# A change to a kernel

A Trainium2 kernel in raw Bass. Each change is traced through the code before it is run; then its result is given, and at the end why.

## The inputs

From the reference program:

~~~python
D_MODEL = 1024
BATCH = 1
SEQ = 256
DEPTH = 2
CTX_LEN = 256
GRID_W = 64
NORM_EPS = 1e-6
HY_WIDTH = 1024
HY_SHORT = 3
HY_EMB = 33
HY_BANDS = (HY_EMB - 1) // 2
HY_HIDDEN = 64
HY_TARGET = 1e-2
HY_SHORT_DECAY_PCT = 0.3
HY_LONG_DECAY_PCT = 1.5
ATT_HEADS = 8
ATT_KV_HEADS = 2
HEAD_DIM = 128
ATT_WIDTH = ATT_HEADS * HEAD_DIM
Q_BLOCK = 128
ROPE_THETA = 10000.0
EVEN_MIX = HY_WIDTH + ATT_WIDTH
EVEN_SPLITS = (3 * HY_WIDTH, HY_WIDTH, ATT_WIDTH, ATT_KV_HEADS * HEAD_DIM, ATT_KV_HEADS * HEAD_DIM, ATT_WIDTH)
EVEN_IN = sum(EVEN_SPLITS)
ML_HEADS = 8
ML_QK = 128
ML_V = 256
ML_WIDTH = ML_HEADS * ML_V
ML_CHUNK = 64
ML_SHORT = 3
ODD_SPLITS = (ML_HEADS * ML_QK, ML_HEADS * ML_QK, ML_WIDTH, ML_WIDTH, ML_WIDTH, 4 * ML_HEADS)
ODD_IN = sum(ODD_SPLITS)
N_EVEN = (DEPTH + 1) // 2
N_ODD = DEPTH // 2
MLA_HEADS = 8
MLA_Q_RANK = 256
MLA_KV_RANK = 128
MLA_NOPE = 64
MLA_ROPE = 32
MLA_V = 64
MOBA_HEADS = 8
MOBA_HEAD_DIM = 64
MOBA_BLOCK = 256
MOBA_TOPK = 3
RET_HEADS = 4
def setup_inputs(seed=0):
    out = dict(first_inputs(seed))
    for name, value in second_inputs(seed + 1).items():
        if name != "x":
            out[name + "_2"] = value
    return out
def setup_inputs(seed=0):
    import zlib
    import numpy as np
    out = dict(_drawn_inputs(seed))
    spreads = {}
    factors = {'g_post': 2.942,
     'e_conv_b': 4.243,
     'e_filt_freq': 6.403,
     'e_q_norm': 8.0,
     'e_k_norm': 8.0,
     'o_conv_b': 8.0,
     'o_head_norm': 3.843,
     'attn_norm_2': 3.288,
     'mla_q_norm_2': 8.0,
     'mla_kv_norm_2': 6.817,
     'ret_gn_w_2': 8.0,
     'ret_gn_b_2': 8.0,
     'final_norm_2': 7.47,
     'mlp_norm_2': 8.0}
    for name, (base, spread) in spreads.items():
        noise = np.random.default_rng([zlib.crc32(name.encode()), seed]).standard_normal(out[name].shape)
        drawn = base * np.exp(spread * noise) if base else spread * noise
        out[name] = jnp.asarray(drawn.astype(out[name].dtype))
    for name, factor in factors.items():
        out[name] = (out[name] * factor).astype(out[name].dtype)
    return out
~~~

## The kernel

This version passes the check below. Parts that the changes do not touch are left out, as marked.

~~~python
from contextlib import ExitStack, contextmanager
import math
import numpy as np
import concourse.bass as bass
from concourse import mybir
ALU = mybir.AluOpType
ACT = mybir.ActivationFunctionType
AX = mybir.AxisListType
F32 = mybir.dt.float32
F32R = mybir.dt.float32r
P = 128
D = 1024
KC = D // P
SEQ = 256
NT = 2 * SEQ // P
LT = SEQ // P
DEPTH = 2
EPS = 1e-6
# ... lines 19 to 25 left out
MLA_Q, MLA_KV, MLA_R, MLA_N = 256, 128, 32, 64
# ... lines 27 to 29 left out
BANK = 512
# ... lines 31 to 48 left out
class Chain:
    def __init__(self, sem):
        self.sem, self.n = sem, 0
    def __call__(self, eng, ins):
        self.n += 1
        ins.then_inc(self.sem, 1)
        eng.wait_ge(self.sem, self.n)
class Core:
    def __init__(self, nc, a, ctx):
        self.nc, self.a, self.ctx = nc, a, ctx
        sb = lambda name, shape: ctx.enter_context(nc.sbuf_tensor(name, shape, F32))
        self.x = sb("x_res", [P, NT, D])
        self.hT = sb("hT", [P, KC, 2 * SEQ])
        self.ring = sb("weights", [P, Stream.RAW, 2048])
        self.cols = sb("cols", [P, NCOL])
# ... lines 64 to 69 stand in the diff
        self.tables_in, self.tables_n = keep("tables_in"), 0
        self.stored = keep("result_stored")
        self.dve_chain = Chain(keep("dve_step"))
# ... lines 73 to 76 left out
    def lasting(self, name):
        return self.ctx.enter_context(self.nc.semaphore(name))
# ... lines 79 to 81 left out
    def sem(self, name):
        s = self.fresh[1].enter_context(self.nc.semaphore(name))
        self.fresh[0].append(s)
        return s
    @contextmanager
    def phase(self):
        old, self.old = self.old, self.fresh
        self.fresh = ([], ExitStack())
        with self.nc.Block() as block:
            if old[0]:
                @block.gpsimd
                def _(pool):
# ... lines 94 to 98 left out
        at = COL_AT[name] + i
        return self.cols[:, at:at + n]
class Split:
    def __init__(self, nc, c, name, shape):
        self.nc = nc
        self.lead = c.enter_context(nc.sbuf_tensor(name + "_lead", shape, F32R))
        self.rest = c.enter_context(nc.sbuf_tensor(name + "_rest", shape, F32R))
# ... lines 106 to 109 left out
    def parts(self, at):
        return self.lead[at], self.rest[at]
class Joined(Split):
    def __init__(self, nc, c, name, shape):
        self.nc = nc
        self.pair = c.enter_context(nc.sbuf_tensor(name + "_pair", [shape[0], 2] + shape[1:], F32R))
        self.lead, self.rest = self.pair[:, 0], self.pair[:, 1]
# ... lines 117 to 123 left out
        mm = nc.tensor.matmul(out, l, r, start=start and i == 0, stop=stop and i == 2)
    return mm
def weight_stream(a):
# ... lines 127 to 146 left out
    def rows(name, w):
# ... lines 148 to 155 left out
    chunks = [(0, 4), (0, 5), (1, 0), (1, 1), (1, 2), (1, 3)]
# ... lines 157 to 172 left out
    for h, at in ((early, 0), (early, 1), (len(halves), 0), (len(halves), 1)):
# ... lines 174 to 206 left out
        self.core = core
# ... lines 208 to 215 left out
        for u, (h, _, _, _, _) in enumerate(self.units):
# ... lines 217 to 219 left out
        self.steps, self.before, self.signalled, self.held = {}, [0], 0, {}
# ... lines 221 to 241 left out
        h, at, k, n, _ = self.units[u]
        return self.slot(h)[:, at:at + k * n]
    def at(self, u):
        _, _, k, n, _ = self.units[u]
# ... lines 246 to 260 left out
        _, _, k, _, _ = self.units[u]
# ... lines 262 to 266 left out
        at = next(steps, None)
# ... lines 268 to 272 left out
        at = next(now[2], None)
# ... lines 274 to 296 left out
    def __init__(self, core, denses, raws=(), prime=None, offsets=(0.02, 0.3, 0.5), late=None, floor=None):
        self.core, self.raws, self.prime, self.offsets = core, raws, prime, offsets
        late = late or (len(core.stream.units), 0)
        self.uses = sorted((u, at + (late[1] if u >= late[0] else 0)) for d in denses for it in d.items for u, at in zip(it.units, it.at))
        if floor:
            self.uses = [(u, max(at, floor[1]) if u >= floor[0] else at) for u, at in self.uses]
        self.vector, self.scalar, self.sync = (self.rests,), (self.leads,), (self.loads,)
# ... lines 304 to 308 left out
        for u, at in self.uses:
            yield w.split_no[u] + w.BUF - 1, at
    def leads(self, act):
        for i, at in self.ahead():
# ... lines 313 to 315 left out
        for i, at in self.ahead():
# ... lines 317 to 319 left out
        w, free = self.core.stream, []
        for i, at in self.ahead():
# ... lines 322 to 328 left out
        for h, at, sem, value in sorted(free, key=lambda z: z[0]):
# ... lines 330 to 334 left out
    def __init__(self, units, at, groups, src, act=None, dve=None, k0=0, ready=None, ready_k=None, first=0, joined=False):
        self.units, self.at, self.groups, self.src, self.act, self.dve, self.k0, self.ready = units, at, groups, src, act, dve, k0, ready
        self.ready_k, self.first, self.joined = ready_k, first, joined
# ... lines 338 to 346 left out
    def __init__(self, core, tag, items, banks, free=None, outs_ready=None, prior=None):
        self.core, self.items, self.banks, self.free, self.outs_ready, self.prior = core, items, banks, free, outs_ready, prior
# ... lines 349 to 422 left out
    def outs(self):
        n = 0
        for it in self.items:
            G = len(it.groups)
            span = it.at[-1] - it.at[-2]
            for g, group in enumerate(it.groups):
                yield n, it, g, self.core.ps[:, self.banks[n % len(self.banks)], 0:(group[3] - group[2]) * (2 if it.joined else 1)], it.at[-2] - (span * (G - it.first) / G if g < it.first else 0) + span * (g + 1) / G + 0.1
                n += 1
    def act_outs(self, act):
        for n, it, g, src, at in self.outs():
# ... lines 433 to 439 left out
        for n, it, g, src, at in self.outs():
# ... lines 441 to 448 left out
class Turned(Stage):
    def __init__(self, core, tag, at, gain, into, scratch, rec, banks, added=None, squared=False, x_in=None, free=None, second=None):
        self.second = second
        self.squared, self.x_in, self.free = squared, x_in, free
        self.core, self.t0, self.gain, self.into, self.scratch, self.rec, self.banks, self.added = core, at, gain, into, scratch, rec, banks, added
        s = lambda n: core.sem(tag + n)
        self.x_ready, self.squares, self.meaned, self.rooted = s("x_ready"), s("squares"), s("meaned"), s("rooted")
        self.rec_ready, self.turned, self.lead_out, self.ready = s("rec_ready"), s("turned"), s("lead_out"), s("h_ready")
        self.tensor, self.vector, self.scalar = (self.turn,), (self.adds, self.stats, self.rests), (self.roots, self.leads)
# ... lines 458 to 471 left out
        core, nc, st = self.core, self.core.nc, self.scratch
# ... lines 473 to 503 left out
        nc, ps, x = self.core.nc, self.core.ps, self.core.x
# ... lines 505 to 525 left out
    def rests(self, dve):
# ... lines 527 to 543 left out
class Turn(Stage):
    def __init__(self, core, tag, blocks, times, banks, act=None, dve=None, ready=None, free=None, lags=(0.3, 0.6)):
        self.core, self.blocks, self.times, self.banks, self.act, self.dve, self.lags = core, blocks, times, banks, act, dve, lags
        self.ready, self.free = ready, free
        self.turned, self.act_out, self.dve_out = core.sem(tag + "turned"), core.sem(tag + "act_out"), core.sem(tag + "dve_out")
# ... lines 549 to 563 left out
    def bank(self, n, w):
        i = self.blocks[n][0]
        return self.core.ps[0:i.shape[1], self.banks[n % len(self.banks)], 0:w]
    def turns(self, pe):
        nc, ps = self.core.nc, self.core.ps
        for n, ins in enumerate(self.blocks):
# ... lines 570 to 581 left out
        for n, ins in enumerate(self.blocks):
# ... lines 583 to 586 left out
    def dve_outs(self, dve):
        for n, ins in enumerate(self.blocks):
            if self.way[n][1]:
# ... lines 590 to 593 left out
                self.dve(n)(dve, self.bank(n, len(ins) * ins[0].shape[0])).then_inc(self.dve_out, 1)
def row_bcast(a, name):
    at, n = ROW_AT[name]
    return a["rows"][at:at + n].partition_broadcast(P)
class FirstRoom:
    def __init__(self, core):
        nc, flat = core.nc, lambda z: z.rearrange("p a b -> p (a b)")
        sb = lambda s, name, shape: s.enter_context(nc.sbuf_tensor(name, shape, F32))
        with ExitStack() as c:
# ... lines 603 to 605 left out
            self.qk = sb(c, "e_qk", [P, 5120])
            self.qT = sb(c, "e_qT", [P, HEADS + KVH, 2 * SEQ])
            self.cond = sb(c, "cond", [P, KC, 32])
# ... lines 609 to 615 stand in the diff
        self.heads = self.qk[:].rearrange("p (t n) -> p t n", t=NT)
class Filter(Stage):
    STEP = math.pi / (2 * SEQ)
    def __init__(self, core, room, banks, layers_at, taps_at, times, sums_at, last_at):
        self.core, self.room, self.banks, self.layers_at, self.taps_at, self.times, self.sums_at, self.last_at = core, room, banks, layers_at, taps_at, times, sums_at, last_at
        self.order = [z[1:] for z in sorted([(at, 0, n) for n, at in enumerate(taps_at)] + [(at, 1, n) for n, at in enumerate(times)])]
        s = lambda n: core.sem("hy_" + n)
        self.small_in, self.filter_in, self.dft_in = s("small_in"), s("filter_in"), s("dft_in")
        self.dense, self.arg_ready, self.sined, self.filt_out = s("dense"), s("arg_ready"), s("sined"), s("filt_out")
        self.absd, self.F_done, self.F_out, self.summed, self.done, self.tabled = s("absd"), s("F_done"), s("F_out"), s("summed"), s("done"), s("tabled")
# ... lines 626 to 633 left out
        self.filt = room.hs.rearrange("p (t d) -> p t d", t=4)
# ... lines 635 to 641 left out
    def fetch(self, eng):
# ... lines 643 to 646 left out
        for i in range(2):
            rows = dft[i * SEQ:(i + 1) * SEQ, :].rearrange("(p e) n -> p (e n)", e=2).rearrange("p (q n) -> p q n", q=4)
# ... lines 649 to 652 left out
        nc, ps = self.core.nc, self.core.ps
# ... lines 654 to 667 left out
    def bank(self, way, n):
        return self.core.ps[:, self.banks[self.order.index((way, n)) % len(self.banks)], :]
    def taps(self, pe):
# ... lines 671 to 680 left out
        core, nc, hd, link = self.core, self.core.nc, self.hd, self.core.dve_chain
# ... lines 682 to 697 left out
        nc, link, T, h = self.core.nc, self.core.dve_chain, self.room.tabs, self.half
# ... lines 699 to 742 left out
        nc, link, z = self.core.nc, self.core.dve_chain, self.absf
# ... lines 744 to 761 left out
    def sums(self, pe):
# ... lines 763 to 772 left out
    def outs(self, dve):
        for n, j, f in self.pieces():
            yield self.times[n] + 1.2
            dve.wait_ge(self.F_done, n + 1)
            self.core.nc.vector.tensor_copy(self.room.F[:, f, j * BANK:(j + 1) * BANK], self.bank(1, n)).then_inc(self.F_out, 1)
    def norms(self, dve):
        yield self.sums_at[1] + 0.8
        dve.wait_ge(self.summed, 1)
        self.core.nc.vector.reciprocal(self.snorm, self.core.ps[:, 5, 0:KC]).then_inc(self.done, 1)
    def ends(self, dve):
        nc, F, link = self.core.nc, self.room.F, self.core.dve_chain
# ... lines 784 to 790 left out
class Mods(Stage):
    def __init__(self, core, tag, room, chunks, units, at, rows, banks, spread_bank, ready, free, lags=(0.3, 0.65, 1.0), by_dve=(), turn_at=None):
        self.core, self.room, self.chunks, self.units, self.at = core, room, chunks, units, at
        self.rows, self.banks, self.spread_bank, self.ready, self.free = rows, banks, spread_bank, ready, free
        self.lags, self.by_dve = lags, by_dve
        self.turn_at = turn_at or [at[2 * i + 1] + lags[1] for i in range(len(chunks))]
# ... lines 797 to 803 stand in the diff
        B = len(self.banks)
        for n, u in enumerate(self.units):
# ... lines 806 to 809 left out
            if r == 0 and i >= B:
                pe.wait_ge(self.rows_out, i - B + 1)
# ... lines 812 to 816 left out
    def copies(self, act):
        w = self.core.stream
        for i in range(len(self.chunks)):
            if i not in self.by_dve:
                yield self.at[2 * i + 1] + self.lags[0]
                act.wait_ge(w.chunk, w.done_at(self.units[2 * i + 1]))
                if i >= len(self.rows):
                    act.wait_ge(self.spread, i - len(self.rows) + 1)
                self.core.nc.scalar.activation(self.rows[i % len(self.rows)], self.core.ps[:, self.banks[i % len(self.banks)], :], ACT.Copy).then_inc(self.rows_out, 1)
    def dve_copies(self, dve):
        w = self.core.stream
        for i in self.by_dve:
            yield self.at[2 * i + 1] + self.lags[0]
            dve.wait_ge(w.chunk, w.done_at(self.units[2 * i + 1]))
# ... lines 831 to 873 stand in the diff
                    nc.vector.tensor_tensor(core.mod[:, l, 0, ks, s], m[:, 0, ks, s], core.col(f"b_sh{l}", n, 4), ALU.add)
# ... lines 875 to 894 stand in the diff
        yield -60
        self.filt.fetch_small(sp)
        self.filt.fetch(sp)
        for h in range(Stream.RAW):
            core.stream.load(sp, h)
        for i, (name, at) in enumerate((("x", 0), ("ctx", LT))):
            sp.dma_start(core.x[:, at:at + LT, :], a[name][0].rearrange("(t p) d -> p t d", p=P)).then_inc(self.x_in[i], 16)
    def begin(self, act):
        core, a = self.core, self.core.a
        yield -60
        act.dma_start(core.cols[:], a["cols"]).then_inc(self.consts, 16)
        act.dma_start(core.ident[:], a["ident"]).then_inc(self.consts, 16)
        act.wait_ge(self.consts, 32)
    def busy(self, pe):
        for at, n in self.idle:
            yield at
            for _ in range(n):
                self.core.nc.tensor.matmul(self.core.ps[:, 7, 0:P], self.core.ident[:], self.core.ident[:], start=True, stop=True)
    def constants(self, eng):
        yield -60
        eng.wait_ge(self.consts, 32)
    def zeros(self, pool):
        yield -60
        self.core.nc.gpsimd.memset(self.room.cond[:], 0.0).then_inc(self.cond_ready, 1)
    def conds(self, act):
        yield -55
# ... lines 921 to 936 stand in the diff
            yield -16.0 + 0.05 * t
            act.wait_ge(self.x_in[t // LT], 16)
# ... lines 939 to 943 left out
    def norms(self, dve):
        core, nc = self.core, self.core.nc
        yield -14.95
        dve.wait_ge(self.squares, 1)
        nc.vector.tensor_scalar(self.mean, self.ssq, 1.0 / D, EPS, ALU.mult, ALU.add).then_inc(self.meaned, 1)
# ... lines 949 to 953 left out
    def turns(self, pe):
        nc, ps, x = self.core.nc, self.core.ps, self.core.x
# ... lines 956 to 964 left out
    def leads(self, act):
        nc, ps, mod = self.core.nc, self.core.ps, self.core.mod
# ... lines 967 to 976 left out
    def rests(self, dve):
        core, h = self.core, self.room.h
# ... lines 979 to 985 left out
class Rotary(Stage):
    def __init__(self, core, room, dense, kv_done, q_done, at):
        self.core, self.room, self.dense, self.kv_done, self.q_done, self.at = core, room, dense, kv_done, q_done, at
        s = lambda n: core.sem("ro_" + n)
        self.tabs_in, self.folded, self.squared, self.summed = core.lasting("rope_in"), s("folded"), s("squared"), s("summed")
        self.meaned, self.rooted, self.ready, self.scales = s("meaned"), s("rooted"), s("ready"), s("scales")
        st = core.small
        self.ssq, self.root, self.rec = (st[:, 16 + 40 * i:56 + 40 * i] for i in range(3))
        self.qs, self.nqs = st[:, 136:168], st[:, 168:200]
# ... lines 995 to 998 left out
        self.done = 0
# ... lines 1000 to 1031 left out
        for i, lo, heads, when in self.pieces():
# ... lines 1033 to 1044 left out
        for i, lo, heads, when in self.pieces():
# ... lines 1046 to 1054 left out
        for i, lo, heads, when in self.pieces():
# ... lines 1056 to 1059 left out
        core, nc, r, link = self.core, self.core.nc, self.room, self.core.dve_chain
        for i, lo, heads, when in self.pieces():
# ... lines 1062 to 1091 left out
        self.core, self.room, self.rotary, self.banks, self.start, self.step, self.out_of = core, room, rotary, banks, start, step, out_of
# ... lines 1093 to 1095 left out
        self.turned, self.probT_ready, self.valued, self.out_done = s("turned"), s("probT_ready"), s("valued"), s("out_done")
# ... lines 1097 to 1112 left out
        for j, at in self.times(0):
# ... lines 1114 to 1121 left out
        nc, ps = self.core.nc, self.core.ps
        for j, at in self.times(0.4):
# ... lines 1124 to 1129 left out
        nc, ps = self.core.nc, self.core.ps
        for j, at in self.times(0.8):
# ... lines 1132 to 1140 left out
        for j, at in self.times(1.3):
# ... lines 1142 to 1147 left out
        nc, ps = self.core.nc, self.core.ps
        for j, at in self.times(1.8):
# ... lines 1150 to 1157 left out
        nc, ps = self.core.nc, self.core.ps
        for j, at in self.times(2.1):
# ... lines 1160 to 1166 left out
        nc, ps = self.core.nc, self.core.ps
        for j, at in self.times(2.7):
# ... lines 1169 to 1178 left out
    def outs(self, dve):
        for j, at in self.times(3.1):
            yield at
            dve.wait_ge(self.valued, j + 1)
            n, t = self.jobs[j]
            o = self.out_of(n)[:, t * P:(t + 1) * P]
            self.core.nc.vector.tensor_tensor(o, self.core.ps[:, self.banks[3], 0:P], o, ALU.mult).then_inc(self.out_done, 1)
def side_taps(core, dve, dst, src, w0, w2):
    nc = core.nc
    S = dst.shape[1] // SEQ
    d, u = (z.rearrange("p (s t) -> p s t", s=S) for z in (dst, src))
    core.dve_chain(dve, nc.vector.scalar_tensor_tensor(out=d[:, :, 1:], in0=u[:, :, :SEQ - 1], scalar=w0,
                                                       in1=d[:, :, 1:], op0=ALU.mult, op1=ALU.add))
    return nc.vector.scalar_tensor_tensor(out=d[:, :, :SEQ - 1], in0=u[:, :, 1:], scalar=w2,
                                          in1=d[:, :, :SEQ - 1], op0=ALU.mult, op1=ALU.add)
class LongConv(Stage):
# ... lines 1195 to 1278 left out
    def products(self, dve):
        nc, X, T2 = self.core.nc, self.X, self.T2
        Y = [self.Y[:, i, :] for i in range(4)]
        for r, (s, j) in enumerate(self.rounds):
            F = [self.room.F[:, i, j * BANK:(j + 1) * BANK] for i in (0, 2, 4, 1)]
# ... lines 1284 to 1304 left out
    def folds(self, dve):
        Y = self.Y
# ... lines 1307 to 1351 left out
    def __init__(self, split):
        self.split = split
# ... lines 1354 to 1356 left out
    def __init__(self, core, tag, source, split, units, at, ahead, free):
        self.core, self.source, self.split, self.units, self.at, self.ahead, self.free = core, source, split, units, at, ahead, free
        self.lead_out, self.ready = core.sem(tag + "lead_out"), core.sem(tag + "ready")
        self.scalar, self.vector = (self.leads,), (self.rests,)
# ... lines 1361 to 1376 left out
    def __init__(self, core, tag, dense, tiles, gate_of, st, junk, tmp, places, x_in=None, by_pool=(), parts=1):
        self.core, self.dense, self.tiles, self.gate_of, self.junk, self.tmp, self.places, self.x_in = core, dense, tiles, gate_of, junk, tmp, places, x_in
        self.by_pool, self.parts = by_pool, parts
        self.ssq, self.mean, self.root, self.rec = (st[:, tiles * i:tiles * (i + 1)] for i in range(4))
        s = lambda n: core.sem(tag + n)
        self.squared, self.meaned, self.rooted, self.read, self.x_ready = s("squared"), s("meaned"), s("rooted"), s("read"), s("x_ready")
        self.vector, self.scalar, self.gpsimd = (self.means, self.products, self.adds), (self.squares, self.roots), (self.pool_adds,)
# ... lines 1384 to 1442 left out
class OddNorm(Stage):
    def __init__(self, core, residual, h, xn, h32, st, places, turn_at):
        self.core, self.residual, self.h, self.xn, self.h32, self.places, self.turn_at = core, residual, h, xn, h32, places, turn_at
        self.ssq, self.mean, self.root, self.rec = (st[:, 4 * i:4 * i + 4] for i in range(4))
        s = lambda n: core.sem("on_" + n)
        self.squared, self.meaned, self.rooted, self.scaled = s("squared"), s("meaned"), s("rooted"), s("scaled")
        self.turned, self.h_out, self.ready = s("turned"), s("h_out"), s("ready")
        self.tensor, self.vector, self.scalar = (self.turns,), (self.means, self.norms, self.rests), (self.stats, self.roots, self.context_norms, self.leads)
# ... lines 1451 to 1486 left out
    def turns(self, pe):
# ... lines 1488 to 1498 left out
    def leads(self, act):
# ... lines 1500 to 1507 left out
    def rests(self, dve):
# ... lines 1509 to 1518 left out
def even_layer(core, room):
# ... lines 1520 to 1524 left out
    filt = Filter(core, r, (0, 1, 2, 3), (-24.9, -23.4), [-21.9, -21.6, -21.3, -21.0, -18.7, -18.4, -16.2, -15.9], [-20.0, -17.5, -14.0, -12.4, -8.6, -5.7, -4.1, -2.2], (-13.6, 1.1), 15.4)
# ... lines 1526 to 1554 left out
    def x_turned(eng):
        eng.wait_ge(enter.turned, KC)
        eng.wait_ge(filt.filt_out, 8)
    dense = Dense(core, "e_in_", items, (0, 1, 2, 3), outs_ready=x_turned, prior=filt.wait_last)
    raws = [first["e_q2"] + 2 * n for n in range(4)] + [first["e_gatt"] + 2 * n for n in range(8)]
    def second_free(pe):
        pe.wait_ge(mods0.rows_out, 4)
# ... lines 1562 to 1580 stand in the diff
            eng.wait_ge(dense.dve_read, 2 * i + 2)
        return wait
    rotary = Rotary(core, r, dense, (8.0, done(0)), ((16.0, done(1)), (24.0, done(2))), 4.0)
    rotary.others_first = lambda pool: pool.wait_ge(mods0.rows_out, 4)
    order = [8, 9] + list(range(8))
    def take_head(n):
        h, gain = order[n], rotary.gcol[:, n < 2:(n < 2) + 1]
        def by_act(act, src):
            nc.scalar.activation(r.qT[:, h, 0:SEQ], src[:, 0:SEQ], ACT.Copy)
            return nc.scalar.activation(r.qT[:, h, SEQ:2 * SEQ], src[:, SEQ:2 * SEQ], ACT.Identity, scale=gain)
        def by_dve(dve, src):
            nc.vector.tensor_copy(r.qT[:, h, 0:SEQ], src[:, 0:SEQ])
            return nc.vector.tensor_scalar(r.qT[:, h, SEQ:2 * SEQ], src[:, SEQ:2 * SEQ], gain, None, ALU.mult)
        return by_act, by_dve
    blocks = [[r.heads[:, t, h * DH:(h + 1) * DH] for t in range(NT)] for h in order]
    head_turn = Turn(core, "ht_", blocks, [18.0, 18.8] + [23.5 + 0.8 * n for n in range(4)] + [30.6 + 0.4 * n for n in range(4)], (6,),
# ... lines 1597 to 1603 stand in the diff
        def act_out(n):
            def out(act, src):
                if after_scores:
# ... lines 1607 to 1610 left out
                return nc.scalar.activation(dst(n), src, ACT.Identity, scale=col("e_cw1", ch), bias=col("e_cb", ch))
# ... lines 1612 to 1630 left out
    X = [z[:, i * BANK:(i + 1) * BANK] for z in (r.F[:, 3, :], r.qk[:, 4096:5120]) for i in range(2)]
# ... lines 1632 to 1639 left out
    def gate_out(n):
# ... lines 1641 to 1649 left out
    x_in = core.sem("x_in_again")
    def reload(act):
# ... lines 1652 to 1655 left out
    D = 64.0
# ... lines 1657 to 1668 left out
    source = SourceSplit(core, "eo_", lambda b: core.hT[:, b, :] if b < KC else x0T[:, b - KC, :], r.h, where["units"], where["at"], 4.0, source_free)
    dense = Dense(core, "e_out_", [Item(**where, groups=[("tokens", t, j * BANK, (j + 1) * BANK) for t in range(NT) for j in range(2)],
                                        src=Rolling(r.h), ready=source.wait_ready, first=4)], range(8), prior=banks_free)
    odd = OddRoom(core)
    st = core.small
    res = Residual(core, "er_", dense, NT, [0, 0, 1, 1], st[:, 0:16], r.qk[:, 2048:3072], (r.qk[:, 3072:4096], r.qk[:, 4096:5120]),
# ... lines 1675 to 1681 stand in the diff
        act.wait_ge(conds, 1)
        for s, name in enumerate(("c", "c_ctx")):
            nc.scalar.activation(r.cond[:, :, s], col(name, 0, KC), ACT.Silu).then_inc(conds, 1)
    def fetch_gate(pool):
# ... lines 1686 to 1701 stand in the diff
        self.split, self.first = split, first
    def lead(self, n):
# ... lines 1704 to 1707 left out
    def parts(self, at):
        lead, rest = self.split.parts(at)
        return lead, self.first[at] if at[1] < 8 else rest
class OddRoom:
    def __init__(self, core):
# ... lines 1713 to 1761 left out
class MlstmGates(Stage):
    def __init__(self, core, odd, at, banks):
        self.core, self.odd, self.at, self.banks = core, odd, at, banks
        s = lambda n: core.sem("mg_" + n)
        self.fetched, self.masked, self.zeroed, self.split = core.lasting("gate_weights_in"), core.lasting("masks_in"), s("zeroed"), s("split")
        self.products, self.logged, self.abs_ready, self.cum_ready = s("products"), s("logged"), s("abs_ready"), s("cum_ready")
        self.turned, self.done = s("turned"), s("done")
        self.tot = core.small[0:40, 80:82]
        self.tensor, self.vector, self.scalar, self.gpsimd = (self.sums, self.turn), (self.splits, self.chain), (self.leads, self.logs), (self.fetch,)
# ... lines 1771 to 1782 left out
    def leads(self, act):
# ... lines 1784 to 1851 left out
    def __init__(self, core, odd, gates, dense, taps_done, banks, starts, step):
        self.core, self.odd, self.gates, self.dense, self.taps_done, self.banks, self.starts, self.step = core, odd, gates, dense, taps_done, banks, starts, step
        s = lambda n: core.sem("ml_" + n)
        self.spread_in = [core.lasting(f"spread_in{i}") for i in range(2)]
        self.negmax, self.decayed, self.floored, self.scored = s("negmax"), s("decayed"), s("floored"), s("scored")
        self.mixed, self.turned, self.WT_ready, self.valued, self.out_done, self.squared = s("mixed"), s("turned"), s("WT_ready"), s("valued"), s("out_done"), s("squared")
        self.tensor = (self.scores, self.turns, self.values)
        self.vector, self.scalar, self.gpsimd = (self.maxima, self.mixes, self.outs), (self.decays, self.copies, self.squares), (self.spreads,)
# ... lines 1860 to 1977 left out
    def __init__(self, core, odd, heads, dense, starts):
        self.core, self.odd, self.heads, self.dense, self.starts = core, odd, heads, dense, starts
        s = lambda n: core.sem("hn_" + n)
        self.gain_in, self.gained, self.meaned, self.rooted, self.scaled = core.lasting("head_gain_in"), s("gained"), s("meaned"), s("rooted"), s("scaled")
        self.vector, self.scalar, self.gpsimd = (self.gains, self.means, self.scales), (self.roots,), (self.fetch,)
# ... lines 1983 to 2025 left out
def odd_layer(core, odd):
    nc, a, ps, first, col = core.nc, core.a, core.ps, core.stream.first, core.col
    gates = MlstmGates(core, odd, 2.1, (4, 5, 6))
# ... lines 2029 to 2032 left out
        def free(eng):
            if i >= 2 and g < 2:
                eng.wait_ge(heads.valued, 4 * (i - 1))
# ... lines 2036 to 2045 left out
    for i in range(4):
        at, cs = 16.0 * i, slice(i * BANK, (i + 1) * BANK)
# ... lines 2048 to 2056 left out
    def taps(act):
# ... lines 2058 to 2062 left out
    norm = HeadNorm(core, odd, heads, dense, [at + 8.6 for at in starts])
    norm.free = lambda pool: pool.wait_ge(gates.turned, 1)
    hs = odd.o_gate
    blocks = [[hs[:, t, k * P:(k + 1) * P] for k in (2 * h, 2 * h + 1) for t in range(LT)] for h in range(ML_H)]
    hsT = odd.out_src
    def turn_ready(pe, n):
        pe.wait_ge(norm.scaled, 2 * n + 2)
        if n < 4:
            pe.wait_ge(heads.valued, 12)
    turn = Turn(core, "od_t_", blocks, [57.0, 58.2, 59.4, 60.6, 63.2, 63.9, 70.0, 76.0], (5,),
# ... lines 2073 to 2077 left out
    out = Dense(core, "o_out_", [Item(**where, groups=[("tokens", t, j * BANK, (j + 1) * BANK) for t in range(LT) for j in range(2)], src=hsT,
                                      ready=lambda pe, q: pe.wait_ge(turn.dve_out, q // 2 + 1), first=2)], (0, 1, 2, 3), prior=lambda pe, n: dense.wait_read(pe, 28 + n))
    at = where["at"][-1]
# ... lines 2081 to 2087 stand in the diff
    def __init__(self, stages, denses, heads, residual, at):
        self.stages, self.denses, self.heads, self.residual, self.at = stages, denses, heads, residual, at
    def tables_free(self, pool):
# ... lines 2091 to 2095 left out
    def turn_free(self, pe):
        self.turned.wait_all(pe)
# ... lines 2098 to 2112 left out
class CausalAttention(Stage):
    N0, N1 = P, 3 * P
    def __init__(self, core, tag, heads, scale, mask, prob, probT, stat, banks, start, step, ready, free):
# ... lines 2116 to 2126 left out
    def scores(self, pe):
        nc, ps = self.core.nc, self.core.ps
        for j, at in self.times(0):
# ... lines 2130 to 2135 left out
            q, k, _, _ = self.heads[j]
# ... lines 2137 to 2162 left out
    def turns(self, pe):
# ... lines 2164 to 2207 left out
    def __init__(self, core, tag, rT, rv, decay, sc, out, banks, start, step, ready, free, decay_ready):
        self.decay_ready = decay_ready
        self.core, self.rT, self.rv, self.decay, self.sc, self.out = core, rT, rv, decay, sc, out
        self.banks, self.start, self.step, self.ready, self.free = banks, start, step, ready, free
        s = lambda n: core.sem(tag + n)
        self.scored, self.decayed, self.valued, self.out_done = s("scored"), s("decayed"), s("valued"), s("out_done")
        self.tensor, self.vector = (self.scores, self.values), (self.decays, self.outs)
# ... lines 2215 to 2253 left out
    def outs(self, dve):
        nc, ps = self.core.nc, self.core.ps
        for j, at in self.times(1.5):
            yield at
            dve.wait_ge(self.valued, j + 1)
            src = ps[:, self.banks[2], 0:2 * RET_V].rearrange("p (t d) -> p t d", t=LT)
            nc.vector.tensor_copy(self.out(j), src).then_inc(self.out_done, 1)
    def wait_all(self, eng):
        eng.wait_ge(self.out_done, RET_H)
class Program(Stage):
    def __init__(self, tensor=(), vector=(), scalar=(), gpsimd=(), sync=()):
        self.tensor, self.vector, self.scalar, self.gpsimd, self.sync = tensor, vector, scalar, gpsimd, sync
class Part:
    def __init__(self, lead, rest):
        self.lead, self.rest = lead, rest
# ... lines 2269 to 2322 left out
def second_layer(core, room, result, l, added, odd_end):
# ... lines 2324 to 2543 left out
    def gn_affine(pool):
# ... lines 2545 to 2550 left out
        step = lambda t, z, op: nc.gpsimd.tensor_tensor(ret_out[:, t, :], ret_out[:, t, :], z, op)
# ... lines 2552 to 2674 left out
    def __init__(self, core, room, product_at, banks, times, out, at):
        self.core, self.room, self.product_at, self.banks, self.by, self.result, self.at = core, room, product_at, banks, times, out, at
        s = lambda n: core.sem("f_" + n)
        self.x_ready, self.squared, self.meaned, self.rooted, self.gained, self.ready = s("x_ready"), s("squared"), s("meaned"), s("rooted"), s("gained"), s("ready")
        st = core.small
        self.ssq, self.part, self.mean, self.root, self.rec = st[:, 24:28], st[:, 28:30], st[:, 30:32], st[:, 32:34], st[:, 34:36]
        self.vector, self.scalar, self.sync = (self.adds, self.means, self.gains, self.scales), (self.squares, self.roots), (self.stores,)
# ... lines 2682 to 2855 left out
~~~

## The check

Each version is built for the chip and then run in the instruction-level simulator with its race detector on. The run must end, and the outputs must be finite and agree with the reference within bounds. A version can fail by a data race, a semaphore race, a deadlock, NaN or inf, wrong values, a read of memory that it has not written, or a refusal by the build. The simulator fills memory that was never written with NaN and refuses most reads of bytes that still belong to an earlier tile. The race detector takes semaphore waits and drains, with what follows from them, as order. Queue order serves between TensorE's matmuls and transposes, except in the row-tile case below; on another engine it does not order a compute instruction's write after an earlier compute instruction's read, whatever the distance. It also counts as data races, when nothing orders them, two engines on one PSUM bank and 32-partition quadrant, reads included; two matmuls from different row tiles of one tiling mode into one bank and quadrant; and two Pool instructions in which different Q7 cores both read or both write the same 16 partitions, the cores being counted from each operand's start partition. A wait on an engine's compute instruction covers its earlier compute instructions. Most reads of SBUF or PSUM bytes last written under another tensor's name are refused, padding included.

## Change 1, to the kernel above

~~~diff
--- before.py
+++ after.py
@@ -64,6 +64,8 @@
         self.ident = sb("ident", [P, P])
         self.ga = sb("ga", [P, 3, D])
         self.mod = sb("mod", [P, 2, 2, KC, 2])
+        self.gate = self.ga[:, 2, 0:72]
+        self.gate_rows = nc.dram_tensor("gate_spread", (3 * KC, P), F32).ap()
         self.small = sb("small", [P, 256])
         self.ps = ctx.enter_context(nc.psum_tensor("psum", [P, 8, BANK], F32))
         keep = lambda name: ctx.enter_context(nc.semaphore(name))
@@ -609,7 +611,6 @@
         self.tabs = self.dft[:].rearrange("p a b -> p (a b)").rearrange("p (i h n) -> p i h n", i=4, h=2)
         self.xs, self.hs, self.qs = flat(core.x[:]), flat(core.hT[:]), flat(self.qT[:])
         self.tmp = [self.xs[:, i * 1024:(i + 1) * 1024] for i in range(2)]
-        self.sel = core.small[:, 202:204]
         self.y1 = self.cond[:].rearrange("p k c -> p (k c)")
         self.junk, self.rows2 = self.xs[:, 2048:2560], self.xs[:, 2560:3072]
         self.v = self.xs[:, 3072:4096].rearrange("p (t n) -> p t n", t=NT)
@@ -797,7 +798,11 @@
         for u in units:
             core.stream.uses(u, 1)
         s = lambda n: core.sem(tag + n)
-        self.rows_out, self.spread, self.taken, self.mod_ready = s("rows_out"), s("spread"), s("taken"), s("mod_ready")
+        self.rows_out, self.spread, self.summed = s("rows_out"), s("spread"), s("summed")
+        self.mod_ready = s("mod_ready") if any(j < 4 for _, j in chunks) else None
+        self.columns = core.small[:, 216:248]
+        self.gate_i = max([i for i, z in enumerate(chunks) if z[1] == 5], default=len(chunks))
+        self.gate_layer = chunks[self.gate_i][0] if self.gate_i < len(chunks) else None
         self.tensor, self.vector, self.scalar = (self.sums, self.turns), (self.dve_copies, self.takes), (self.copies,)
     def sums(self, pe):
         nc, ps, w, cond = self.core.nc, self.core.ps, self.core.stream, self.room.cond
@@ -831,43 +836,45 @@
             if i >= len(self.rows):
                 dve.wait_ge(self.spread, i - len(self.rows) + 1)
             self.core.nc.vector.tensor_copy(self.rows[i % len(self.rows)], self.core.ps[:, self.banks[i % len(self.banks)], :]).then_inc(self.rows_out, 1)
+    def spread_at(self, i):
+        return i + 1 + (i > self.gate_i)
+    def summed_at(self, i):
+        return i + 1 + 2 * (i > self.gate_i)
+    def rows_at(self):
+        return self.turn_at[self.gate_i] + 0.7
     def turns(self, pe):
-        nc, ps, sel = self.core.nc, self.core.ps, self.room.sel
+        nc, ps, bank = self.core.nc, self.core.ps, self.spread_bank[0]
         for i, (l, j) in enumerate(self.chunks):
             yield self.turn_at[i]
             if i == 0:
                 self.free(pe)
             pe.wait_ge(self.rows_out, i + 1)
-            if j >= 4:
-                for s in range(2 - l):
-                    mm = nc.tensor.matmul(ps[:, self.spread_bank[s], :], sel[:, s:s + 1].broadcast_to([P, P]), self.rows[i % len(self.rows)], start=True, stop=True)
-            else:
-                done = sum(2 for z in self.chunks[:i] if z[1] in (2, 3))
-                if done:
-                    pe.wait_ge(self.mod_ready, done)
-                for b in range(4):
-                    o = (4 * j + b) * 2
-                    mm = nc.tensor.matmul(ps[:, self.spread_bank[0], o:o + 2], self.rows[i % len(self.rows)][:, b * P:(b + 1) * P], sel, start=True, stop=True)
+            if i:
+                pe.wait_ge(self.summed, self.summed_at(i - 1) + 2 * (i - 1 == self.gate_i))
+            for b in range(4):
+                mm = nc.tensor.transpose(ps[:, bank, b * P:(b + 1) * P], self.rows[i % len(self.rows)][:, b * P:(b + 1) * P], self.core.ident[:])
             mm.then_inc(self.spread, 1)
-            if j >= 4 and i + 1 < len(self.chunks):
-                yield self.turn_at[i + 1] - 0.05
-                pe.wait_ge(self.taken, i + 1)
+            if i == self.gate_i:
+                yield self.rows_at()
+                pe.wait_ge(self.summed, i + 2)
+                g, n = 2 * l, 2 - l
+                nc.tensor.transpose(ps[0:KC * n, bank, 0:P], self.core.gate[:, 32 + KC * g:32 + KC * (g + n)], self.core.ident[:]).then_inc(self.spread, 1)
     def takes(self, dve):
         core, nc, ps, link = self.core, self.core.nc, self.core.ps, self.core.dve_chain
         for i, (l, j) in enumerate(self.chunks):
-            if j >= 4:
-                yield self.turn_at[i] + self.lags[2] - self.lags[1]
-                dve.wait_ge(self.spread, i + 1)
-                for s in range(2 - l):
-                    cs = slice((j - 4) * BANK, (j - 3) * BANK)
-                    o, t = core.ga[:, 2 * l + s, cs], self.b_tmp
-                    link(dve, nc.vector.tensor_tensor(t, ps[:, self.spread_bank[s], :], self.b_rows[:, cs], ALU.add))
-                    ins = nc.vector.tensor_tensor(o, t, o, ALU.mult)
-                    link(dve, ins) if s == 0 and l == 0 else ins.then_inc(self.taken, 1)
-            elif j >= 2:
-                yield self.turn_at[i] + self.lags[2] - self.lags[1]
-                dve.wait_ge(self.spread, i + 1)
-                m = ps[:, self.spread_bank[0], 0:32].rearrange("p (h k s) -> p h k s", h=2, s=2)
+            yield self.turn_at[i] + self.lags[2] - self.lags[1]
+            dve.wait_ge(self.spread, self.spread_at(i))
+            parts = ps[:, self.spread_bank[0], :].rearrange("p (b c r) -> p b r c", b=4, c=4)[:, :, 0:2, :]
+            sums = self.columns[:, 8 * j:8 * j + 8] if j < 4 else core.gate[:, 24 + 8 * j:32 + 8 * j]
+            nc.vector.tensor_reduce(sums.rearrange("p (b s) -> p b s", s=2), parts, AX.X, ALU.add).then_inc(self.summed, 1)
+            if i == self.gate_i:
+                self.gate_columns(dve, l)
+                yield self.rows_at() + 0.3
+                dve.wait_ge(self.spread, i + 2)
+                nc.vector.tensor_copy(self.gate_out, ps[0:KC * (2 - l), self.spread_bank[0], 0:P]).then_inc(self.summed, 1)
+            if 2 <= j < 4:
+                dve.wait_ge(self.summed, self.summed_at(i))
+                m = self.columns.rearrange("p (h k s) -> p h k s", h=2, s=2)
                 ks = slice(4 * j - 8, 4 * j - 4)
                 n = 4 * j - 8
                 for s in range(2):
@@ -875,20 +882,44 @@
                     link(dve, nc.vector.tensor_tensor(core.mod[:, l, 1, ks, s], m[:, 1, ks, s], core.col(f"b_sc{l}", n, 4), ALU.add))
                     nc.vector.scalar_tensor_tensor(out=core.mod[:, l, 1, ks, s], in0=core.mod[:, l, 1, ks, s], scalar=1.0,
                                                    in1=core.col(f"g_pre{l}", n, 4), op0=ALU.add, op1=ALU.mult).then_inc(self.mod_ready, 1)
+    def gate_columns(self, dve, l):
+        core, nc = self.core, self.core.nc
+        dve.wait_ge(self.summed, self.gate_i + 1)
+        sums = core.gate[:, 56:72].rearrange("p (k s) -> p k s", s=2)
+        bias, gain = core.gate[:, KC * l:KC * l + KC], core.gate[:, KC * (2 + l):KC * (3 + l)]
+        for s in range(2 - l):
+            g = core.gate[:, 32 + KC * (2 * l + s):32 + KC * (2 * l + s + 1)]
+            core.dve_chain(dve, nc.vector.tensor_tensor(g, sums[:, :, s], bias, ALU.add))
+            ins = nc.vector.tensor_tensor(g, g, gain, ALU.mult)
+            core.dve_chain(dve, ins) if s < 1 - l else ins.then_inc(self.summed, 1)
+class GateConstants(Stage):
+    def __init__(self, core, rows, bank, at, loaded, free):
+        self.core, self.rows, self.bank, self.at, self.loaded, self.free = core, rows, bank, at, loaded, free
+        self.turned = core.sem("gc_turned")
+        self.tensor, self.vector = (self.turns,), (self.outs,)
+    def turns(self, pe):
+        yield self.at
+        self.free(pe)
+        pe.wait_ge(self.loaded, 16)
+        self.core.nc.tensor.transpose(self.core.ps[:, self.bank, 0:4 * KC], self.rows, self.core.ident[0:4 * KC, 0:4 * KC]).then_inc(self.turned, 1)
+    def outs(self, dve):
+        yield self.at + 0.3
+        dve.wait_ge(self.turned, 1)
+        self.core.dve_chain(dve, self.core.nc.vector.tensor_copy(self.core.gate[:, 0:4 * KC], self.core.ps[:, self.bank, 0:4 * KC]))
 class Enter(Stage):
     def __init__(self, core, room, filt, mods):
         self.core, self.room, self.filt, self.mods = core, room, filt, mods
         self.turn_at = [-11.1, -10.8, -9.2, -8.9, -2.8, -2.5, -0.9, -0.6]
         self.idle = [(-24.5, 7), (-23.2, 10)]
         s = lambda n: core.sem("in_" + n)
-        self.consts, self.x_in, self.cond_ready, self.sel_ready = s("consts"), (s("x"), s("ctx")), s("cond"), s("sel")
+        self.consts, self.x_in, self.cond_ready = s("consts"), (s("x"), s("ctx")), s("cond")
         self.squares, self.meaned, self.rooted, self.scaled = s("squares"), s("meaned"), s("rooted"), s("scaled")
         self.turned, self.h_out, self.ready = s("turned"), s("h_out"), s("h_ready")
         st = core.small
         self.ssq, self.mean, self.root, self.rec = (st[:, 4 * i:4 * i + 4] for i in range(4))
         self.h32 = room.qk[:, 4096:5120].rearrange("p (i n) -> p i n", i=2)
         self.tensor, self.vector, self.scalar, self.gpsimd, self.sync = (
-            (self.constants, self.busy, self.turns), (self.constants, self.select, self.norms, self.rests), (self.begin, self.conds, self.stats, self.leads),
+            (self.constants, self.busy, self.turns), (self.constants, self.norms, self.rests), (self.begin, self.conds, self.stats, self.leads),
             (self.zeros,), (self.load,))
     def load(self, sp):
         core, a = self.core, self.core.a
@@ -921,16 +952,8 @@
         act.wait_ge(self.cond_ready, 1)
         for s, name in enumerate(("c", "c_ctx")):
             self.core.nc.scalar.activation(self.room.cond[:, :, s], self.core.col(name, 0, KC), ACT.Silu).then_inc(self.cond_ready, 1)
-    def select(self, dve):
-        core, nc, link = self.core, self.core.nc, self.core.dve_chain
-        yield -55
-        sel, z = self.room.sel, lambda c: core.ident[:, 32 * c:32 * c + 2]
-        link(dve, nc.vector.tensor_tensor(sel, z(0), z(1), ALU.add))
-        link(dve, nc.vector.tensor_tensor(sel, sel, z(2), ALU.add))
-        nc.vector.tensor_tensor(sel, sel, z(3), ALU.add).then_inc(self.sel_ready, 1)
     def wait_rows(self, pe):
         pe.wait_ge(self.cond_ready, 3)
-        pe.wait_ge(self.sel_ready, 1)
     def stats(self, act):
         core, nc = self.core, self.core.nc
         for t in range(NT):
@@ -1562,19 +1585,19 @@
         pe.wait_ge(enter.h_out, 2 * KC)
         pe.wait_ge(filt.done, 1)
     mods1 = Mods(core, "m1_", r, [(0, 4), (0, 5), (1, 0), (1, 1), (1, 2), (1, 3)], raws, [15.9 + 2 * n for n in range(12)],
-                 (r.rows2,), (4,), (5, 7), second_free, lambda pe: None)
-    mods1.b_rows, mods1.b_tmp = r.hs[:, 0:1024], r.hs[:, 2048:2560]
-    gates_in = core.lasting("gates_in")
+                 (r.rows2,), (4,), (5,), second_free, lambda pe: None)
+    mods1.gate_out = core.ga[0:2 * KC, 2, P:2 * P]
+    gates_in = core.gates_in = core.lasting("gates_in")
+    gate_consts = GateConstants(core, core.ga[0:4 * KC, 2, 2 * P:3 * P], 7, 17.0, gates_in, second_free)
     def fetch_gates(pool):
         yield -4.0
-        for g in range(3):
-            pool.dma_start(core.ga[:, g, :], row_bcast(a, f"g_post{g // 2}")).then_inc(gates_in, 16)
-        pool.wait_ge(filt.F_done, 8)
-        pool.wait_ge(filt.absd, 8)
-        pool.dma_start(mods1.b_rows, row_bcast(a, "b_ga0")).then_inc(gates_in, 16)
-    def gates_there(dve):
-        yield 18.2
-        dve.wait_ge(gates_in, 16 * 4)
+        pool.dma_start(gate_consts.rows, a["rows"][0:4 * KC * P].rearrange("(r p) -> r p", p=P)).then_inc(gates_in, 16)
+        yield 24.5
+        pool.wait_ge(mods1.summed, mods1.gate_i + 3)
+        pool.dma_start(core.gate_rows[0:2 * KC], mods1.gate_out).then_inc(gates_in, 16)
+        pool.wait_ge(gates_in, 32)
+        for g in range(2):
+            pool.dma_start(core.ga[:, g, :], core.gate_rows[KC * g:KC * g + KC].rearrange("r p -> (r p)").partition_broadcast(P)).then_inc(gates_in, 16)
     def done(i):
         def wait(eng):
             eng.wait_ge(dense.act_read, 2 * i + 2)
@@ -1597,7 +1620,7 @@
                      act=lambda n: take_head(n)[0] if n % 2 == 0 else None, dve=lambda n: take_head(n)[1] if n % 2 else None,
                      ready=lambda pe, n: pe.wait_ge(rotary.ready, 1 if n < 2 else 2 + (n - 2) // 4), free=second_free)
     run_stages(core, [dense, enter, filt, mods0, mods1, rotary, head_turn, Feed(core, (dense,), (mods0, mods1), prime=(-4.4, -4.3, -2.0), late=(first["e_q2"], 1.75)),
-                      Program(gpsimd=(fetch_gates,), vector=(gates_there,))])
+                      gate_consts, Program(gpsimd=(fetch_gates,))])
     gT = r.qk[:, 0:4096].rearrange("p (k t) -> p k t", k=KC)
     tmp = r.qk[:, 4096:5120].rearrange("p (i t) -> p i t", i=2)
     def conv_items(name, chan0, at, dst, own_tmp=False, after=None, after_scores=False):
@@ -1675,7 +1698,7 @@
                    [tuple(D + z for z in row) for row in ((29.6, 29.7, 29.9, 30.1), (29.8, 30.0, 30.3, 30.4), (31.5, 31.8, 32.0, 35.3), (32.62, 32.78, 32.8, 35.6))], x_in=lambda eng: eng.wait_ge(x_in, 32))
     mods2 = Mods(core, "m2_", r, [(1, 4), (1, 5)], range(first["mod1g"], first["mod1g"] + 4), [D + z for z in (32.1, 32.2, 32.7, 32.75)], (r.qs[:, 2560:3072], r.qs[:, 3072:3584]), (1, 3), (1,),
                  lambda pe: (pe.wait_ge(conds, 3), pe.wait_ge(res.read, 2)), lambda pe: None, lags=(1.4, 5.9, 6.2))
-    mods2.b_rows, mods2.b_tmp = r.qs[:, 1024:2048], r.qs[:, 2048:2560]
+    mods2.gate_out = core.ga[0:KC, 2, P:2 * P]
     conds = core.sem("conds")
     def cond_again(act):
         yield D + 2.0
@@ -1686,16 +1709,19 @@
         yield D
         pool.wait_ge(conv.mixed, 16)
         nc.gpsimd.memset(r.cond[:], 0.0).then_inc(conds, 1)
-        pool.wait_ge(source.ready, 14)
-        pool.dma_start(mods2.b_rows, row_bcast(a, "b_ga1")).then_inc(gates_in, 16)
-    def gate_there(dve):
-        yield D + 38.2
-        dve.wait_ge(gates_in, 16 * 5)
+        yield D + 39.9
+        pool.wait_ge(mods2.summed, mods2.gate_i + 3)
+        pool.dma_start(core.gate_rows[2 * KC:3 * KC], mods2.gate_out).then_inc(gates_in, 16)
+        pool.wait_ge(gates_in, 16 * 5)
+        pool.dma_start(core.ga[:, 2, :], core.gate_rows[2 * KC:3 * KC].rearrange("r p -> (r p)").partition_broadcast(P)).then_inc(gates_in, 16)
+    def gates_there(dve):
+        yield D + 29.85
+        dve.wait_ge(gates_in, 16 * 4)
     norm = OddNorm(core, res, odd.h, r.hs.rearrange("p (t d) -> p t d", t=NT), r.qs[:, 4096:5120].rearrange("p (i n) -> p i n", i=4),
                    st[:, 16:32], [tuple(D + z for z in row) for row in ((30.6, 30.8, 30.9), (30.9, 31.2, 31.3), (35.5, 36.5, 36.6, 36.85), (35.85, 36.6, 36.62, 36.95))], ((D + 32.5, 0.15), (D + 38.2, 0.3)))
     qk = odd_queries(core, odd, norm, D + 33.2, lambda pe, n: pe.wait_ge(res.read, 3 + n // 2))
     run_stages(core, [dense1, att, conv, dense, source, res, norm, mods2, qk, Feed(core, (dense1, dense, qk), (mods2,), floor=(where["units"][-1], D + 33.0)),
-                      Program(scalar=(reload, cond_again), vector=(gate_there,), gpsimd=(fetch_gate,))])
+                      Program(scalar=(reload, cond_again), vector=(gates_there,), gpsimd=(fetch_gate,))])
     return odd
 class HeadFeatures:
     def __init__(self, split, first):
@@ -2081,7 +2107,10 @@
     res = Residual(core, "or_", out, LT, [2, 2], core.small[:, 64:72], core.hT[:, 0:2, :].rearrange("p k t -> p (k t)"),
                    [core.hT[:, 2 + 2 * i:4 + 2 * i, :].rearrange("p k t -> p (k t)") for i in range(2)],
                    [(at - 1.0, at - 0.99, at - 0.9, at - 0.89), (at - 0.85, at - 0.825, at - 0.78, at - 0.77)], parts=2)
-    end = OddEnd([gates, dense, Program(scalar=(taps,)), heads, norm, turn, out, res], (dense, out), heads, res, at)
+    def gate_there(dve):
+        yield at - 1.0
+        dve.wait_ge(core.gates_in, 16 * 6)
+    end = OddEnd([gates, dense, Program(scalar=(taps,), vector=(gate_there,)), heads, norm, turn, out, res], (dense, out), heads, res, at)
     end.turned = turn
     return end
 class OddEnd:
~~~

### Trace

1. Hunks in order.
- Core: `self.gate = ga[:, 2, 0:72]` and a DRAM tensor `gate_spread` (24, 128).
- FirstRoom: `sel` (small 202:204) goes.
- Mods init: `taken` becomes `summed`, `mod_ready` becomes optional, `columns` = small 216:248, and `gate_i` is new.
- Turns and takes: four 128-column transposes fill the spread bank, then a DVE reduce; the gate chunk adds one more transpose and a copy.
- `gate_columns` and `GateConstants` (bank 7) are new.
- Enter: `select` and `sel_ready` go.
- mods1: spread bank (5,), `gate_out` = ga[0:16, 2, 128:256]. `fetch_gates` is rewritten and its waits on F_done and absd go.
- mods2: `gate_out` = ga[0:8, 2, 128:256]. `fetch_gate` is rewritten and its wait on source.ready goes; `gates_there` moves to D+29.85.
- Odd layer: `gate_there` waits for 96.

2. Reduce geometry. Old `sel` summed partitions 32c+s for c = 0..3. After transposing block b, bank column b*128+32c+r holds row partition 32c+r. The view `"p (b c r) -> p b r c"` cut to r in 0:2 is [P,4,2,4]. AX.X sums c and gives [P,4,2], matching `"p (b s)"`. For j<4 the destination is 8j..8j+8, equal to the old `o = (4*j+b)*2`, so the `(h k s)` view still finds shift in h=0 and scale in h=1. One PSUM input to a DVE reduce into fp32 SBUF is legal.

3. Gate columns. j=4 writes gate 56:64 and j=5 writes 64:72; `gate[:, 56:72]` as (k s) has k=4(j-4)+b. Bias is at 8l and gain at 16+8l. Results go to 32:40 and 40:48 for l=0, and 48:56 for l=1. The transpose reads 32:48 into ps[0:16], or 48:56 into ps[0:8]. Sizes match `gate_out` and `gate_rows[0:16]`, `[16:24]`. The formula (sum+bias)*gain equals the old one.
Does `a["rows"][0:4096]` hold b_ga0, b_ga1, g_post0, g_post1 in that order? ROW_AT is left out, so this cannot be decided here.

4. `summed` in mods1, gate_i=1: chunk 0 →1, chunk 1 →2, gate_columns →3, gate_out copy →4, chunks 2..5 →5..8. Turn 1 waits summed_at(0)=1. The gate transpose waits i+2=3. Turn 2 waits summed_at(1)+2=4. Turn 3 waits summed_at(2)=5. Takes with j=2 (i=4) waits summed_at(4)=7, its own reduce. gate_columns waits 2. In mods2 the counts are 1, 2, 3, 4. All agree.

5. `spread` in mods1: 1, 2, gate 3, chunks 2..5 → 4..7. Takes waits spread_at(2)=4, which is right. But `copies` still waits `i - len(self.rows) + 1`: for i=3 that is 3, met by the gate transpose and not by chunk 2's transposes. Can ACT overwrite rows2 while the PE reads it? ACT also waits `w.chunk` at `done_at(units[7])`. Unit 7 is placed at 29.9, and chunk 2's turn at 25.9+0.65=26.55, earlier in the PE queue. The Trainium skill's TensorE page states that MATMULs start and complete in program order, so a later PE completion covers the transposes. i=4 (unit 9 at 33.9, turn 3 at 30.55) and i=5 (unit 11 at 37.9, turn 4 at 34.55) close likewise. The stale constant is harmless. mods2 has two rows and two chunks, so this wait is never emitted.

6. Bank 5 reuse: the gate transpose overwrites columns 0:128 after summed 3, which covers chunk 1's reduce. Turn 2 follows summed 4, the copy. No bank meeting between PE and DVE remains. mods0's bank now fills 512 columns rather than 32; its bank number is in left-out lines, so sharing there cannot be checked.

7. Same-engine write after read on `columns`: mods0 reads small 216:248 and mods1's chunk (1,0) writes it on DVE much later. GateConstants at 17.3 and gate_columns at 22.9 both issue through `dve_chain`, whose wait covers earlier DVE instructions. Within one Mods, chunk j=3 writes 24:32 while j=2's ops read 0:4 pairs and 16:24; these are disjoint. Whether a hidden line uses small 216:248 is not shown; printed uses stop at 200.

8. GateConstants: the DMA lands [32,128] in ga[0:32, 2, 256:384]. The PE waits gates_in 16, the only increment possible then, since the next DMA waits summed 4. The transpose gives [128,32] with a 32×32 identity. Bank 7 was mods1's second spread bank in this phase, under the same `second_free`. DVE copies to gate 0:32 through the chain before gate_columns reads it at 22.9.

9. gates_in totals: 16 constants, 32 store, then two broadcasts to 64. Pool waits 32 before reading `gate_rows`, so the DRAM read follows the write. DVE waits 64 at D+29.85. The next increment needs mods2.summed 4, later on DVE, so no different increment can meet that wait. Pool waits 80, the full sum, then broadcasts into ga[:, 2, :]. That overwrites gate 0:72 and gate_out: the PE read is covered by the copy behind summed 4, and the store's read by the 80. DVE waits 96 at at-1.0. The semaphore is lasting, so it survives phases.

10. Do the moved waits precede the reads? Residual places are (29.6, 29.7, 29.9, 30.1) with the wait at 29.85, and (at-1.0, at-0.99, at-0.9, at-0.89) with the wait at at-1.0. Which entry times `products` is left out; the third precedes nothing unwaited, and in order squares, means, products, adds it fits both lists.

11. Deadlock order, mods1: PE 22.55, DVE 22.9, PE 23.25, DVE 23.55, Pool 24.5. mods2: PE 38.1, DVE 38.4, PE 38.65, DVE 38.95, PE 39.35, DVE 39.65, Pool 39.9. Every wait points backwards in time.

12. Removed waits: F_done, absd and source.ready guarded writes into hs and qs that no longer exist. Whether Rotary's Pool work leaned on the first two is in left-out lines; `others_first` carries its own wait. `sel_ready` guarded only `sel`. `b_rows`, `b_tmp` and `taken` have no printed reader.

13. Weighing: the printed lines show no fault. The riskiest access is ACT's rewrite of rows2 with a spread count one short, closed by the `w.chunk` wait and in-order PE completion. What remains open is unseen: the order of rows, mods0's bank and small 216:248. The forecast is that the version should pass.

Verdict before the run: it passes the check (chance of passing: 76 in 100).

### Result

The version passed the check. It also gave the right result on a Trainium2 chip.

## Why change 1 passed

A near version failed with a data race:

~~~text
RaceCondition: Single-core race (core 0)
WRITE(hT) without proper synchronization with prior op READ(hT) that updates gates_in to 32, but this WRITE only waited on gates_in >= 16. The prior op is SDMA packets on SWDGE queue 0 (qPoolDynamic) engines 0,1,2,3,4,5,6,7,8,9,10,11,12,13,14,15 (#6 on engine 0).
Prior Instruction I-1564 :  PL DMACopy wait:S[m1_summed]>=4 out=[dt.float32@gate_spread_set:[[128, 16], [1, 128]]] in=[dt.float32@hT_set+2048:[[4096, 16], [1, 128]]] queue=qPoolDynamic mode=Copy oob_is_err=True cce_op=AluOpType.bypass single_packet=False ant_dge_precooked=False  update:S[gates_in]+=16
[cut]
~~~

From that version to this one (the hunks that bear on the fault; 2 others are left out):

~~~diff
--- before.py
+++ after.py
@@ -1587,11 +1587,9 @@
     mods1 = Mods(core, "m1_", r, [(0, 4), (0, 5), (1, 0), (1, 1), (1, 2), (1, 3)], raws, [15.9 + 2 * n for n in range(12)],
                  (r.rows2,), (4,), (5,), second_free, lambda pe: None)
-    mods1.gate_out = r.hs[0:2 * KC, 2048:2048 + P]
+    mods1.gate_out = core.ga[0:2 * KC, 2, P:2 * P]
     gates_in = core.gates_in = core.lasting("gates_in")
-    gate_consts = GateConstants(core, r.hs[0:4 * KC, 0:P], 7, 17.0, gates_in, second_free)
+    gate_consts = GateConstants(core, core.ga[0:4 * KC, 2, 2 * P:3 * P], 7, 17.0, gates_in, second_free)
     def fetch_gates(pool):
         yield -4.0
-        pool.wait_ge(filt.F_done, 8)
-        pool.wait_ge(filt.absd, 8)
         pool.dma_start(gate_consts.rows, a["rows"][0:4 * KC * P].rearrange("(r p) -> r p", p=P)).then_inc(gates_in, 16)
         yield 24.5
~~~

The change stages the gate rows in `core.ga[0:2 * KC, 2, P:2 * P]`, and a pool DMA stores them to `gate_rows`. The weak place is whoever next writes those bytes while that store may still be reading. In the printed lines two writes follow. `mods2.gate_out` rewrites partitions 0 to 7 on the vector engine near D+39.65, after `gates_there` waits `gates_in` for 64 at D+29.85. The final broadcast into `core.ga[:, 2, :]` comes after `pool.wait_ge(gates_in, 16 * 5)`. Both waits cover the first store's 32.

The near version staged mods1's rows in `r.hs[0:2 * KC, 2048:2048 + P]`, which is `hT`. Its message names the store I-1564 reading `hT_set+2048`, with an update of `gates_in` to 32, and a later write of `hT` that had waited only for 16. The writer is cut, so which instruction it is stays open. Moving the rows to `ga` takes the store off a buffer that other work rewrites.

The rule comes from the message and the skill's DMA page: a DMA's read of its source counts as finished for another engine that has waited for its full completion count. The removed `filt.F_done` and `filt.absd` waits guarded `hs`, which the constants load no longer touches.

The trace in hindsight. The forecast was right. Steps 8 and 9 decided it: step 9 follows `gates_in` through 16, 32, 64, 80 and 96 and orders the store before the last broadcast. It does not examine the nearer overwrite, mods2's copy into the same `ga` columns that mods1's store reads; the 64 it counts closes that pair. Steps 3, 6, 7, 10 and 12 rested partly on left-out lines: the order of `rows`, mods0's bank, hidden uses of `small`, the time of the products and Rotary's pool work. The pass settles these for the simulator, and the correct chip result supports the values there. Step 5's short `spread` count met no failure.

To carry over. When a change makes a DMA read a staging area inside a shared buffer, find each later writer of those bytes, in following phases too, and check that a wait for that DMA's full completion count, or a drain that covers that DMA, orders it.
